# A change to a kernel

A Trainium2 kernel in raw Bass. Each change is traced through the code before it is run; then its result is given, and at the end why.

## The inputs

From the reference program:

~~~python
D_MODEL = 1024
BATCH = 1
SEQ = 256
DEPTH = 2
CHUNK = 64
HG_HEADS = 4
HG_DK = 128
HG_W = HG_HEADS * HG_DK
RET_HEADS = 4
RET_DK = 128
RET_DV = 256
RET_QK = RET_HEADS * RET_DK
RET_V = RET_HEADS * RET_DV
ML_HEADS = 4
ML_DK = 128
ML_DV = 256
ML_QK = ML_HEADS * ML_DK
ML_V = ML_HEADS * ML_DV
CONV_W = 4
D_FF = 4 * D_MODEL
EPS = 1e-6
GATE_CAP = 15.0
ROPE_BASE = 10000.0
N_EVEN = (DEPTH + 1) // 2
N_ODD = DEPTH // 2
EVEN_IN = 4 * HG_W + 2 * RET_QK + 2 * RET_V
EVEN_OUT = HG_W + RET_V
ODD_IN = 2 * ML_QK + 2 * ML_V + 2 * ML_HEADS
DEPTH_2 = 1
DN_HEADS = 4
DN_HEAD_DIM = 128
DN_WIDTH = DN_HEADS * DN_HEAD_DIM
DN_CONV = 4
DN_CHUNK = 64
MB_HEADS = 8
MB_HEAD_DIM = 64
MB_WIDTH = MB_HEADS * MB_HEAD_DIM
MB_BLOCK = 256
MB_TOPK = 3
MB_QCHUNK = 32
N_BRANCH = 2
IN_COLS = 4 * DN_WIDTH + 2 * DN_HEADS + 4 * MB_WIDTH + N_BRANCH * D_MODEL
NORM_EPS = 1e-6
_drawn_inputs = setup_inputs
def setup_inputs(seed=0):
    out = dict(first_inputs(seed))
    for name, value in second_inputs(seed + 1).items():
        if name != "x":
            out[name + "_2"] = value
    return out
def setup_inputs(seed=0):
    import zlib
    import numpy as np
    out = dict(_drawn_inputs(seed))
    spreads = {}
    factors = {'hg_lower_bound': 2.918,
     'od_conv_b': 7.428,
     'g_pre_2': 8.0,
     'g_post_2': 8.0,
     'a_log_2': 5.963,
     'dn_norm_g_2': 8.0}
    for name, (base, spread) in spreads.items():
        noise = np.random.default_rng([zlib.crc32(name.encode()), seed]).standard_normal(out[name].shape)
        drawn = base * np.exp(spread * noise) if base else spread * noise
        out[name] = jnp.asarray(drawn.astype(out[name].dtype))
    for name, factor in factors.items():
        out[name] = (out[name] * factor).astype(out[name].dtype)
    return out
~~~

## The kernel

This version passes the check below. Parts that the changes do not touch are left out, as marked.

~~~python
from contextlib import ExitStack
import numpy as np
import concourse.bass as bass
import concourse.mybir as mybir
from concourse.alu_op_type import AluOpType as ALU
F32 = mybir.dt.float32
F32R = mybir.dt.float32r
BF16 = mybir.dt.bfloat16
ACT = mybir.ActivationFunctionType
AX = mybir.AxisListType.X
P = 128
T = 256
TT = T // P
D = 1024
DC = D // P
EPS = 1e-6
H = 4
# ... lines 18 to 21 left out
SPLIT = 4
NEG = -1e30
def plan_tiles():
# ... lines 25 to 31 left out
    def rows(name, w, r0, n):
        for i in range(n // 256):
            tiles.append((name, "C", w, r0 + 256 * i, 0))
    columns = dict(hf=512, hq=0, hi=1024, hg=1536, rq=2048, rk=2560, rv0=3072, rv1=3584, rg0=4096, rg1=4608)
# ... lines 36 to 68 left out
TILES = plan_tiles()
FIRST = {}
LAST = {}
# ... lines 72 to 74 left out
    LAST[_t[0]] = _n + 1
# ... lines 76 to 88 left out
def plan_lin():
# ... lines 90 to 97 left out
            if ada_summed(l, i):
                out.append("*" + ada_summed(l, i))
        return out
# ... lines 101 to 107 stand in the diff
_LIN = plan_lin()
LIN = {name.lstrip("*"): n for n, name in enumerate(_LIN)}
SPECIAL = {name[1:]: n for n, name in enumerate([g for g in _LIN if g[0] == "*"])}
# ... lines 111 to 117 left out
def constants():
    f = np.float32
    s, t = np.arange(P)[:, None], np.arange(P)[None, :]
    ident = np.eye(P, dtype=f)
    ones = np.ones((P, P), f)
# ... lines 123 to 127 left out
    dk = 128
# ... lines 129 to 138 left out
    at, out = 0, {}
# ... lines 140 to 154 left out
NCOL = _at
ROWS = ["n0post", "n0mpost", "n1post", "n1mpost", "bgate", "gpost"]
O_AT = dict(q=0, k=1024, v=2048, og=4096, w=6144, pt=7680, rows=9216, junk=13568, pre=15616, y=0)
# ... lines 158 to 173 stand in the diff
        def sb(name, shape, dt=F32):
            return ctx.enter_context(nc.sbuf_tensor(name, shape, dt))
        def sem(name):
            return ctx.enter_context(nc.semaphore(name))
# ... lines 178 to 182 left out
        h_hi = sb("h_hi", [P, 12, T], F32R)
        h_lo = sb("h_lo", [P, 12, T], F32R)
# ... lines 185 to 191 left out
        stat = sb("stat", [P, 160])
        ada_col = sb("ada_col", [P, 16])
        gat = sb("gat", [P, 80])
# ... lines 195 to 201 stand in the diff
            return cst[0:rows_, C_AT[name][0]:C_AT[name][1]]
        ident, ones = const_of("ident"), const_of("ones")
        def gate(name, n=8):
            return gat[:, GATE[name]:GATE[name] + n]
# ... lines 206 to 213 left out
        def own_blocks(ap, b, at=None):
            c = 64 * b if at is None else at
            return ap[64 * b:64 * b + 64, :].rearrange("p (n t) -> p n t", n=8)[:, :, c:c + 64]
        def by_tile(ap):
            return ap.rearrange("p (t h) -> p t h", t=TT)
# ... lines 219 to 232 left out
        tile_used = sem("tile_used")
        lin_special = sem("lin_special")
# ... lines 235 to 247 left out
        xx_ready = sem("xx_ready")
        ht_ready = sem("ht_ready")
# ... lines 250 to 256 stand in the diff
        gates_done = sem("gates_done")
        z_gate = sem("z_gate")
# ... lines 259 to 261 left out
        crow_done = sem("crow_done")
# ... lines 263 to 267 left out
        rows_ready = sem("rows_ready")
        conv_ready = sem("conv_ready")
        taps_ready = sem("taps_ready")
# ... lines 271 to 275 left out
        l2_done = sem("l2_done")
        erow_ready = sem("erow_ready")
# ... lines 278 to 281 left out
        p_done = sem("p_done")
        p_copied = sem("p_copied")
# ... lines 284 to 290 stand in the diff
        u_done = sem("u_done")
        v_ready = sem("v_ready")
# ... lines 293 to 317 left out
            def after(s, n=1):
                seen[s.name] = seen.get(s.name, 0) + n
                eng.wait_ge(s, seen[s.name])
            return after
        def filled(eng, name):
            if name in SPECIAL:
                eng.wait_ge(lin_special, SPECIAL[name] + 1)
            else:
                eng.wait_ge(tile_used, ORDINAL[LAST[name]])
        def pair(name):
            return lin[LIN[name] % 2]
        def freed(name):
            return lin_free[LIN[name] % 2]
        def read_out(eng, name):
            eng.wait_ge(freed(name), LIN[name] // 2 + 1)
# ... lines 333 to 360 left out
        def _(pool):
            pool.wait_ge(x_loaded[1], 16)
            pool.dma_start(msk[:, :], masks).then_inc(s_even, 16)
# ... lines 364 to 371 stand in the diff
                        pool.wait_ge(v_conv, o)
                    pool.wait_ge(s_even, 32)
# ... lines 374 to 387 left out
                pool.dma_start(rowbuf[:, :], rows[i:i + 1, :].to_broadcast([P, D])).then_inc(s_row, 16)
        @block.tensor
        def _(pe):
            after = counter(pe)
            late = []
            def open_pair(name):
                g = LIN[name]
                if g >= 2:
                    pe.wait_ge(lin_free[g % 2], g // 2)
# ... lines 397 to 399 left out
            def passes(dst, st_hi, st_lo, mv_hi, mv_lo, first, last):
                pe.matmul(dst, st_hi, mv_hi, start=first, stop=False)
                pe.matmul(dst, st_hi, mv_lo, start=False, stop=False)
                return pe.matmul(dst, st_lo, mv_hi, start=False, stop=last)
            def project_feature_major(name, halves=(0, 1)):
                if 0 in halves:
                    open_pair(name)
                for i in halves:
                    hi, lo = split_tile(FIRST[name] + i)
# ... lines 409 to 414 left out
            def project_token_major(name, halves=(0, 1), token_tiles=(0, 1)):
                if 0 in halves:
                    open_pair(name)
                for i in halves:
                    hi, lo = split_tile(FIRST[name] + i)
# ... lines 420 to 466 left out
            def transposes(names, src, first=0, to=None):
                for i, name in enumerate(names):
# ... lines 469 to 473 left out
                    mm.then_inc(lin_special, 1)
                late.extend(((first if to is None else to) + 4 * i, name) for i, name in enumerate(names))
            def norm_in(names):
                for t in range(TT):
                    after(xn_ready)
                    for i, name in enumerate(names):
# ... lines 480 to 485 left out
                        if t == TT - 1:
                            mm.then_inc(lin_special, 1)
                late.extend((4 * i, name) for i, name in enumerate(names))
            def turned(t, b, names, done, scaled=False):
# ... lines 490 to 495 left out
                for k in range(4 * b, 4 * b + 4):
                    at = LEAD["xs"] + t * D + k * P
                    src = arena[:, at:at + P] if scaled else x[:, t, k * P:(k + 1) * P]
                    mm = pe.transpose(pair(names[t])[:, k * P:(k + 1) * P], src, ident)
                mm.then_inc(xt_done, 1)
            def lead(name, names, done, scaled=False):
                def products(i, t, ks):
                    hi, lo = split_tile(FIRST[name] + i)
# ... lines 504 to 522 left out
                    turned(1, 0, names, done)
                    products(1, 0, range(4))
                    turned(1, 1, names, done)
# ... lines 526 to 535 stand in the diff
                for c in range(4):
                    for t in range(TT):
                        at = c * T + t * P
                        z = LEAD["z"] + t * 512 + c * P
                        mm = pe.transpose(pair(name)[:, at:at + P], arena[:, z:z + P], ident)
                mm.then_inc(lin_special, 1)
# ... lines 542 to 570 left out
            def ada_sum(name):
# ... lines 572 to 578 left out
                mm.then_inc(lin_special, 1)
# ... lines 580 to 664 left out
            accumulate_rows("ev_out", lambda c: chunk((c + 8) % 12), True, True, {1: last_heads},
                            first_turned(("n0c0", "n0c1"), 0))
            mlp(0, first_turned(("n1a0", "n1a1"), 1))
# ... lines 668 to 677 stand in the diff
            def gate_sums():
                after(sp_ready)
                at = GATE_ACC["sum"]
                tri = const_of("causal")[:, 0:P]
                for t in range(TT):
                    o = acc[:, at + 4 * t:at + 4 * t + 4]
                    if t == 1:
                        pe.matmul(o, ones, gate("sp")[:, 0:4], start=True, stop=False)
                    mm = pe.matmul(o, tri, gate("sp")[:, 4 * t:4 * t + 4], start=t == 0, stop=True)
                mm.then_inc(cum_done, 1)
            def turned_columns(at, src):
                for t in range(TT):
# ... lines 690 to 699 stand in the diff
                open_pair(name)
                for h in range(H):
                    sel = ident[0:H, h:h + 1].to_broadcast([H, P])
                    mm = pe.matmul(pair(name)[:, h * n:(h + 1) * n], sel, row(w, base)[:, t0:t0 + n], start=True, stop=True)
                mm.then_inc(lin_special, 1)
# ... lines 705 to 712 left out
            turned_columns(GATE_ACC["row"], stat[:, 56:64]).then_inc(crow_done, 1)
# ... lines 714 to 744 left out
            mm.then_inc(lin_special, 1)
# ... lines 746 to 756 left out
            def at(name, n=P, off=0):
                return arena[:, S_AT[name] + off:S_AT[name] + off + n]
            def srow(i):
                return row(i, S_AT["rows"])
            def fill(name, half):
                (project_feature_major if name in ("dk", "dq", "dv", "bq", "bk") else project_token_major)(name, (half,))
            def sum_squares(src):
                after(l2_sq)
                for i in range(8):
                    for b in range(2):
# ... lines 767 to 777 stand in the diff
            lead_turned("dk")
            fill("dq", 0)
# ... lines 780 to 817 stand in the diff
            fillers = [(n, i) for n in ("bk", "bv", "bz", "gd0") for i in range(2)]
            fill(*fillers[0])
# ... lines 820 to 864 left out
            mm.then_inc(lin_special, 1)
# ... lines 866 to 958 left out
        def _(act):
# ... lines 960 to 962 left out
            def link(ins):
                steps[0] += 1
                ins.then_inc(act_step, 1)
                act.wait_ge(act_step, steps[0])
            def split_until(n):
                for j in range(split_next[0], min(n, n_tiles)):
                    if is_ada(j):
                        continue
                    o = ORDINAL[j]
                    act.wait_ge(loaded[j % RAW], 16 * (j // RAW + 1))
                    if o >= SPLIT:
                        act.wait_ge(tile_used, o - SPLIT + 1)
                    act.copy(w_hi[:, o % SPLIT, :], raw[:, j % RAW, :]).then_inc(hi_done, 1)
                split_next[0] = max(split_next[0], min(n, n_tiles))
            def ahead(name):
                split_until(past(name, 3))
# ... lines 979 to 997 left out
            def boundary(name, names, gain, bias=None):
# ... lines 999 to 1008 left out
                def h_part(t, b):
                    after(xt_done)
                    for k in range(4 * b, 4 * b + 4):
                        ins = act.activation(h_hi[:, k, t * P:(t + 1) * P], pair(names[t])[:, k * P:(k + 1) * P], ACT.Identity,
                                             scale=gain(k), bias=0.0 if bias is None else bias(k))
# ... lines 1014 to 1043 left out
            def lead_out(name, t, func, scaled=True):
# ... lines 1045 to 1051 left out
                act.activation(arena[:, z:z + 512], acc[:, t * 512:(t + 1) * 512], func,
                               scale=r_of(t) if scaled else 1.0).then_inc(z_out, 1)
# ... lines 1054 to 1058 left out
            def to_h(names, gain, bias=None, dst=h_hi, first=0):
                for i, name in enumerate(names):
                    filled(act, name)
                    for c in range(4):
                        k = first + 4 * i + c
                        ins = act.activation(dst[:, k, :], pair(name)[:, c * T:(c + 1) * T], ACT.Identity,
                                             scale=gain(k), bias=0.0 if bias is None else bias(k))
# ... lines 1066 to 1125 left out
            def copy_out(name, dst, func=ACT.Copy):
                ahead(name)
                filled(act, name)
                act.activation(dst.rearrange("p (t c) -> p t c", t=TT) if len(dst.shape) == 2 else dst,
                               pair(name)[:, :].rearrange("p (t c) -> p t c", t=TT), func).then_inc(freed(name), 1)
# ... lines 1131 to 1177 left out
            def row(i, base=O_AT["rows"]):
# ... lines 1179 to 1189 left out
            def scaled_out(name, dst, func=ACT.Copy):
# ... lines 1191 to 1194 left out
                ins.then_inc(freed(name), 1)
# ... lines 1196 to 1201 left out
            act.activation(gate("z", 16), gate("z", 16), ACT.Tanh, scale=1 / 15.0).then_inc(tanh_done, 1)
            copy_out("mq", arena[:, O_AT["pre"]:O_AT["pre"] + 1024])
            after(abs_ready)
            act.activation(gate("e"), gate("mag"), ACT.Exp, scale=-1.0).then_inc(exp_ready, 1)
# ... lines 1206 to 1214 left out
            act.wait_ge(cols_read, 1)
            act.activation(stat[:, 72:80], stat[:, 64:72], ACT.Exp).then_inc(exp_ready, 1)
# ... lines 1217 to 1219 left out
            act.activation(w, w, ACT.Exp, scale=-1.0).then_inc(w_exp_ready, 1)
# ... lines 1221 to 1234 left out
            def at(name, n=1024, off=0):
                return arena[:, S_AT[name] + off:S_AT[name] + off + n]
            def srow(i):
                return row(i, S_AT["rows"])
# ... lines 1239 to 1249 left out
            act.activation(gate("e"), gate("mag"), ACT.Exp, scale=-1.0).then_inc(exp_ready, 1)
            split_until(LAST["dk"] + 4)
            conv_silu(S_AT["k"])
            act.wait_ge(silu_ready, 3)
# ... lines 1254 to 1279 stand in the diff
            act.wait_ge(v_conv, 3)
            silu(S_AT["v"])
            copy_out("bq", at("bq"))
            filled(act, "dvt")
            for i in range(8):
                ins = act.activation(at("vb", P, i * P), pair("dvt")[:, i * P:(i + 1) * P], ACT.Copy, scale=stat[:, 128 + i:129 + i])
            ins.then_inc(freed("dvt"), 1)
# ... lines 1287 to 1292 left out
            for l in range(2, 8):
                split_until(LAST["bq"] + 3 + l)
                after(p_done)
                if l < 7:
                    act.copy(at("Pm", 512), acc[:, 0:512]).then_inc(p_copied, 1)
                else:
                    act.copy(low("Pm", 1), acc[64:P, 0:512]).then_inc(p_copied, 1)
# ... lines 1300 to 1303 left out
            act.activation(at("wt", 512), acc[:, 512:1024], ACT.Copy, scale=-1.0).then_inc(wt_ready, 1)
            after(s_done)
            act.copy(at("S", 512), acc[:, 1024:1536]).then_inc(wt_ready, 1)
# ... lines 1307 to 1319 left out
            for g in range(3):
                filled(act, f"bt{g}")
                act.copy(at("pt", 1024, g * 1024), pair(f"bt{g}")[:, :]).then_inc(freed(f"bt{g}"), 1)
# ... lines 1323 to 1332 left out
        def _(dve):
# ... lines 1334 to 1336 left out
            def link(ins):
                steps[0] += 1
                ins.then_inc(dve_step, 1)
                dve.wait_ge(dve_step, steps[0])
            def split_until(n):
                for j in range(split_next[0], min(n, n_tiles)):
                    r = raw[:, j % RAW, :]
                    if is_ada(j):
                        i, part = int(TILES[j][0][3:]), TILES[j][4] // 512
                        dve.wait_ge(loaded[j % RAW], 16 * (j // RAW + 1))
                        if i >= 2 and part == 0:
                            dve.wait_ge(lin_special, SPECIAL[f"ada{i - 2}"] + 1)
                        a = ada_acc[:, i % 2, :]
                        for k in range(4):
                            w = r[:, k * 512:(k + 1) * 512]
                            ck = stat[:, 48 + 4 * part + k:49 + 4 * part + k]
                            if part == 0 and k == 0:
                                link(dve.tensor_scalar(a, w, ck, None, ALU.mult))
                            elif k < 3:
                                link(dve.scalar_tensor_tensor(a, w, ck, a, ALU.mult, ALU.add))
                            else:
                                dve.scalar_tensor_tensor(a, w, ck, a, ALU.mult, ALU.add).then_inc(tile_split, 1)
                                dve.wait_ge(tile_split, j + 1)
                        continue
                    o = ORDINAL[j]
                    dve.wait_ge(hi_done, o + 1)
                    hi = w_hi[:, o % SPLIT, :]
                    dve.tensor_tensor(w_lo[:, j % RAW, :], r, hi.bitcast(F32), ALU.subtract).then_inc(tile_split, 1)
                split_next[0] = max(split_next[0], min(n, n_tiles))
            def ahead(name):
                split_until(past(name, 3))
            def root(n, width):
                after(ss_ready)
                dve.tensor_scalar(stat[:, 16:16 + n], stat[:, 0:n], 1.0 / width, EPS, ALU.mult, ALU.add).then_inc(ms_ready, 1)
                after(sd_ready)
                link(dve.reciprocal(stat[:, 0:n], stat[:, 32:32 + n]))
            def after_squares(t):
                after(ss_ready)
                dve.tensor_scalar(stat[:, 16 + t:17 + t], stat[:, 2 * t:2 * t + 1], stat[:, 2 * t + 1:2 * t + 2], EPS * D,
                                  ALU.add, ALU.add).then_inc(ms_ready, 1)
# ... lines 1377 to 1383 left out
            def scales_in(t):
                after(ss_ready)
                tile_root(t)
                dve.tensor_scalar(arena[:, t * P:(t + 1) * P], ident, stat[:, 8 + t:9 + t], None, ALU.mult).then_inc(xn_ready, 1)
            def to_h(names, gain, bias=None, dst=(h_hi, h_lo), first=0):
                for i, name in enumerate(names):
                    for c in range(4):
# ... lines 1391 to 1393 left out
                        src = pair(name)[:, c * T:(c + 1) * T]
                        hi = dst[0][:, k, :].bitcast(F32)
                        lo = dst[1][:, k, :]
# ... lines 1397 to 1402 left out
                    ins.then_inc(freed(name), 1)
# ... lines 1404 to 1408 left out
            def updated(t):
                for c in range(2):
                    x_half = x[:, t, c * 512:(c + 1) * 512]
                    dve.scalar_tensor_tensor(x_half, gained(t, c), stat[:, 8 + t:9 + t], x_half, ALU.mult, ALU.add).then_inc(x_done, 1)
# ... lines 1413 to 1419 left out
            def boundary(name, names, gain, bias=None):
                row = rowbuf[:, :]
                def x_mean(t):
                    after(xx_ready, 2)
                    dve.tensor_scalar(stat[:, 18 + t:19 + t], stat[:, 4 + 2 * t:5 + 2 * t], stat[:, 5 + 2 * t:6 + 2 * t], EPS * D,
                                      ALU.add, ALU.add).then_inc(ms_ready, 1)
                def x_scale(t):
                    after(sd_ready)
# ... lines 1428 to 1439 stand in the diff
                    after(ht_hi)
                    ks = range(4 * b, 4 * b + 4)
                    def of(part, k):
                        return part[:, k, t * P:(t + 1) * P]
                    def src(k):
# ... lines 1445 to 1457 left out
                    ins.then_inc(ht_ready if b == 0 else freed(names[t]), 1)
# ... lines 1459 to 1498 left out
            def gate_weights(name):
                after(wg_hi_ready)
                w = col(name, 0, 64).rearrange("p (k m) -> p k m", k=DC)
                dve.tensor_tensor(wg_lo, w, wg_hi.bitcast(F32), ALU.subtract).then_inc(wg_ready, 1)
# ... lines 1503 to 1566 left out
            def keep(l):
# ... lines 1568 to 1578 left out
                src = acc[:, a:a + 512].rearrange("p (n t) -> p n t", n=8)
# ... lines 1580 to 1618 left out
            def scaled_heads(width, dst, heads, gate=None):
                for t in range(TT):
                    for h in heads:
                        i = t * H + h
                        src = acc[:, i * width:(i + 1) * width]
# ... lines 1624 to 1660 left out
            def mlp(l):
                ahead(f"up{l}_0")
                every = arena[:, LEAD["r"]:LEAD["r"] + T].rearrange("p (o t) -> p o t", o=1).to_broadcast([P, 4, T])
                for i in range(8):
# ... lines 1665 to 1671 left out
                    if i > 0:
                        filled(dve, name)
                        at = 8192 + (i % 2) * 1024
                        dve.scalar_tensor_tensor(arena[:, at:at + 1024].rearrange("p (c t) -> p c t", c=4),
                                                 pair(name)[:, :].rearrange("p (c t) -> p c t", c=4), 0.0, every,
                                                 ALU.max, ALU.mult).then_inc(freed(name), 1)
# ... lines 1678 to 1686 left out
            def ada_columns(i):
                filled(dve, f"ada{i}")
                p = pair(f"ada{i}")[:, 0:4]
                if i < 2:
                    dve.tensor_tensor(ada_col[:, 4 * i:4 * i + 4], p, col("bshift", 4 * i, 4), ALU.add).then_inc(freed(f"ada{i}"), 1)
                else:
                    j = 4 * (i - 2)
                    dst = ada_col[:, 8 + j:12 + j]
                    dve.tensor_tensor(dst, p, col("bscale", j, 4), ALU.add).then_inc(freed(f"ada{i}"), 1)
# ... lines 1696 to 1702 left out
            def row(i, base=O_AT["rows"]):
                return arena[0:H, base + i * T:base + (i + 1) * T]
            def conv(name, pre, dst, weight, chunk, taps=4):
                read_out(dve, name)
                for j in reversed(range(taps)):
                    o = taps - 1 - j
                    for b in range(4):
                        src = arena[:, pre + b * T:pre + (b + 1) * T - o]
# ... lines 1711 to 1719 left out
            def rest_of_log1p():
# ... lines 1721 to 1726 left out
                link(dve.tensor_scalar(sp, q2, 1.0 / 17, None, ALU.mult))
                for i in range(7, 0, -1):
                    link(dve.scalar_tensor_tensor(sp, sp, 1.0 / (2 * i + 1), q2, ALU.add, ALU.mult))
# ... lines 1730 to 1745 stand in the diff
            link(dve.tensor_scalar(by_tile(gate("src")), th[:, :, 4:8], -15.0, None, ALU.mult))
            magnitude()
            conv("mq", O_AT["pre"], O_AT["q"], "convw", 0)
            rest_of_log1p()
            dve.engine_nop().then_inc(sp_ready, 1)
            split_until(LAST["mq"] + 5)
            after(cum_done)
            link(dve.tensor_copy(gate("sum"), acc[:, GATE_ACC["sum"]:GATE_ACC["sum"] + 8]))
            dve.scalar_tensor_tensor(by_tile(stat[:, 56:64]), th[:, :, 0:4], 15.0, by_tile(gate("sum")), ALU.mult, ALU.add).then_inc(c_gate, 1)
# ... lines 1755 to 1758 left out
            dve.tensor_tensor(pre.rearrange("p (c t) -> p c t", c=4), pair("mk")[:, :].rearrange("p (c t) -> p c t", c=4), every,
                              ALU.mult).then_inc(freed("mk"), 1)
# ... lines 1761 to 1763 left out
            dve.tensor_tensor_scan(row(8), row(5), acc[0:H, GATE_ACC["row"]:GATE_ACC["row"] + T], 0.0, ALU.mult, ALU.max).then_inc(crow_ready, 1)
            split_until(LAST["mv0"] + 3)
            after(cols_done)
            dve.tensor_tensor(stat[:, 64:72], gate("sum"), acc[:, GATE_ACC["m"]:GATE_ACC["m"] + 8], ALU.subtract).then_inc(cols_read, 1)
            filled(dve, "mrow")
            w3 = arena[:, O_AT["w"]:O_AT["w"] + 1536].rearrange("p (h t) -> p h t", h=H)
            for h in range(H):
                src = pair("mrow")[:, h * T:(h + 1) * T]
                dve.tensor_scalar(w3[:, h, 0:T], src, stat[:, 56 + h:57 + h], 0.0, ALU.subtract, ALU.max)
                ins = dve.tensor_scalar(w3[:, h, T:T + P], src[:, P:T], stat[:, 60 + h:61 + h], 0.0, ALU.subtract, ALU.max)
            ins.then_inc(freed("mrow"), 1)
            read_out(dve, "mrow")
            dve.engine_nop().then_inc(w_diff_ready, 1)
# ... lines 1777 to 1786 left out
            dve.tensor_copy(stat[:, 80:88], pair("mden")[:, 0:8]).then_inc(freed("mden"), 1)
# ... lines 1788 to 1794 left out
            dve.tensor_scalar(stat[:, 16:24], stat[:, 16:24], 1.0 / 256, EPS, ALU.mult, ALU.add).then_inc(ms_ready, 1)
# ... lines 1796 to 1815 left out
            boundary("down1_7", ("n2a0", "n2a1"), lambda k: ada_col[:, 8 + k:9 + k], lambda k: ada_col[:, k:k + 1])
            def at(name, n=1024, off=0):
                return arena[:, S_AT[name] + off:S_AT[name] + off + n]
            def srow(i):
# ... lines 1820 to 1828 stand in the diff
            conv("dk", S_AT["pre"], S_AT["k"], "convd", 4)
            rest_of_log1p()
            ealog = gate("ealog", 4).rearrange("p (o h) -> p o h", o=1).to_broadcast([P, TT, 4])
            dve.scalar_tensor_tensor(by_tile(gate("sum")), by_tile(gate("sp")), -1.0, ealog, ALU.mult, ALU.mult).then_inc(sp_ready, 1)
            split_until(LAST["dk"] + 4)
            def over_blocks(m):
                return m.rearrange("p (o t) -> p o t", o=1).to_broadcast([P, 8, P])
            def lengths(reads):
                after(cols_done)
                dve.tensor_scalar(stat[:, 16:24], acc[:, 0:8], EPS, None, ALU.add).then_inc(cols_read, 1)
# ... lines 1839 to 1852 stand in the diff
                                        ALU.mult, ALU.add))
            g, less, whole, rest = (srow(i).rearrange("p (t a m) -> p t a m", t=TT, a=2) for i in (7, 8, 9, 2))
            def end(a):
                return g[:, :, a, 63:64].to_broadcast([H, TT, 64])
# ... lines 1857 to 1859 left out
            link(dve.tensor_tensor(whole[:, :, 1, :], g[:, :, 1, :], end(0), ALU.add))
            for a in range(2):
# ... lines 1862 to 1879 stand in the diff
                    for a in range(2):
                        c = h * T + t * P + a * 64
                        j = 96 + (a * TT + t) * H + h
                        ins = dve.tensor_scalar(at("D", 64, c), pair("drow")[:, c:c + 64], stat[:, j:j + 1], 0.0, ALU.subtract, ALU.min)
# ... lines 1884 to 1889 stand in the diff
                dve.tensor_scalar(at("kbg", P, h * P), pair("dkt")[:, i * P:(i + 1) * P], stat[:, 136 + h:137 + h], None, ALU.mult)
                ins = dve.tensor_scalar(at("ke", P, h * P), pair("dkt")[:, h * P:(h + 1) * P], stat[:, 112 + h:113 + h], None, ALU.mult)
            ins.then_inc(freed("dkt"), 1)
            read_out(dve, "dkt")
            dve.engine_nop().then_inc(kbg_ready, 1)
# ... lines 1895 to 1897 left out
            dve.tensor_tensor(at("qg", 512).rearrange("p (h t) -> p h t", h=H), q3,
                              pair("deg")[:, 0:512].rearrange("p (h t) -> p h t", h=H), ALU.mult).then_inc(freed("deg"), 1)
            read_out(dve, "deg")
            dve.engine_nop().then_inc(qg_ready, 1)
# ... lines 1902 to 1905 left out
            link(dve.tensor_tensor(at("at"), at("D"), at("beta"), ALU.mult))
            after(sc_done)
            dve.tensor_tensor(at("qk"), at("D"), acc[:, 1024:2048], ALU.mult)
            dve.tensor_tensor(at("at"), at("at"), acc[:, 0:1024], ALU.mult).then_inc(at_ready, 1)
# ... lines 1910 to 1912 left out
            dve.tensor_tensor(y8, over_blocks(ident), y8, ALU.subtract).then_inc(Y_ready, 1)
# ... lines 1914 to 1933 left out
            dve.tensor_tensor(at("grow"), pair("gate")[:, :], rowbuf[:, :], ALU.add).then_inc(freed("gate"), 1)
# ... lines 1935 to 1940 left out
            for g in range(2):
                after(bs_done)
                dve.scalar_tensor_tensor(at("s", 1536, g * 1536).rearrange("p (h t) -> p h t", h=4), sc[:, :, 0:384], 64 ** -0.5,
                                         blk, ALU.mult, ALU.add).then_inc(bs_ready, 1)
# ... lines 1945 to 1951 left out
            def gated(i, gate):
# ... lines 1953 to 1957 left out
                else:
                    own = acc[:, i * 1024:(i + 1) * 1024].rearrange("p (t c) -> p t c", t=TT)
                    link(dve.tensor_tensor(sig, own, sig, ALU.mult))
                    dve.tensor_tensor(mix, mix, sig, ALU.add).then_inc(mix_ready, 1)
# ... lines 1962 to 1987 left out
def _host_layout(i):
# ... lines 1989 to 2032 left out
    rows = np.stack([g[0, 1], g[0, 3], g[1, 1], g[1, 3], b[2 * D:], np.asarray(i["g_post_2"][0])])
# ... lines 2034 to 2046 left out
~~~

## The check

Each version is built for the chip and then run in the instruction-level simulator with its race detector on. The run must end, and the outputs must be finite and agree with the reference within bounds. A version can fail by a data race, a semaphore race, a deadlock, NaN or inf, wrong values, a read of memory that it has not written, or a refusal by the build. The simulator fills memory that was never written with NaN and refuses most reads of bytes that still belong to an earlier tile.

## Change 1, to the kernel above

~~~diff
--- before.py
+++ after.py
@@ -101,7 +101,7 @@
     g += mlp(0)
     g += ["n1a0", "n1a1", "*mq", "mk", "mv0", "mv1", "*mrow", "mo0", "*mden", "mo1", "*y1a", "*y1b"]
     g += mlp(1)
-    g += ["n2a0", "n2a1", "*dk", "dq", "dz", "*dkn", "dv", "*dqn", "*dbeta", "*drow", "*dkt", "bq",
+    g += ["n2a0", "n2a1", "*dk", "dq", "dz", "dv", "*drow", "*dbeta", "*dkt", "bq",
           "*deg", "*dvt", "bk", "bv", "bz", "gd0", "*gate", "gd1", "*dyt", "*bt0", "*bt1", "*bt2",
           "gm0", "*by", "gm1", "*byt", "*y2a", "*y2b"]
     return g
@@ -158,16 +158,16 @@
 S_AT = dict(k=0, q=1024, v=2048, bq=3072, qg=4096, vb=5120, D=6144, at=7168, X=8192, Y=9216, Pm=10240, am=11264,
             qk=13312, z=14336, rows=15360,
             pre=10240,
-            sqk=9216, sqq=8192, dia=6144, beta=8192,
+            sqk=9216, sqq=8192, beta=8192,
             kbg=4608, ke=16640, v0=8192, v1=8704, S=10240, wt=10752,
             bk=1024, bv=2048, bz=0, grow=15360, sig_gd0=7168, sig_gd1=6144,
             ydn=11264, s=8192, pt=11264, ymb=7168, mix=4096, sig_gm0=8192, sig_gm1=9216)
 ARENA = 17920
 E_AT = dict(qs=0, k=1024, b=2048, D=3072, Z0=4096, Z1=5120, scd=6144, sco=7168, vhg=7680, rq=8704, rk=9728,
             ghg=10752, rv=11776, gret=13824, swap_rq=13824, swap_rk=14848, even=15872, y=0, pt=3072, junk=4608)
-LEAD = dict(xs=8192, bias=4096, z=11264, diag=17408, r=17664)
+LEAD = dict(xs=8192, bias=4096, z=11264, r=17664)
 GATE = dict(z=0, src=16, mag=24, e=32, q=40, q2=48, sp=56, sum=64, ealog=72)
-GATE_ACC = dict(z=1536, sum=1552, m=1568, row=1664, brow=1024)
+GATE_ACC = dict(z=1536, sum=1568, m=1584, row=1664)
 SUMS = ["ev_out", "down0_7", "od_out", "down1_7", "out"]
 def build(nc, weights, cols, rows, const, const_even, masks, x_in, out, stop=None):
     with ExitStack() as ctx:
@@ -195,7 +195,8 @@
         arena = sb("arena", [P, ARENA])
         lin = [ctx.enter_context(nc.psum_tensor(f"lin{i}", [P, 1024], F32)) for i in range(2)]
         acc = ctx.enter_context(nc.psum_tensor("acc", [P, 2048], F32))
-        wg_hi, wg_lo = (h[:, 8, 0:64].rearrange("p (k m) -> p k m", k=DC) for h in (h_hi, h_lo))
+        wg = h_hi[:, 8, 0:128].rearrange("p (k a m) -> p k a m", k=DC, a=2)
+        wg_hi, wg_lo = wg[:, :, 0, :], wg[:, :, 1, :]
         def col(name, i=0, n=1, rows_=P):
             return colbuf[0:rows_, COL[name] + i:COL[name] + i + n]
         def const_of(name, rows_=P):
@@ -250,7 +251,6 @@
         lead_done = sem("lead_done")
         z_out = sem("z_out")
         r_done = sem("r_done")
-        rd_ready = sem("rd_ready")
         rb_done = sem("rb_done")
         r_ready = sem("r_ready")
         tanh_done = sem("tanh_done")
@@ -284,7 +284,8 @@
         lv_done = sem("lv_done")
         X_ready = sem("X_ready")
         Y_ready = sem("Y_ready")
-        diag_ready = sem("diag_ready")
+        length_ready = sem("length_ready")
+        norm_done = sem("norm_done")
         cols_done = sem("cols_done")
         cols_read = sem("cols_read")
         half_done = sem("half_done")
@@ -364,8 +365,8 @@
             pool.dma_start(arena[:, E_AT["even"]:E_AT["even"] + CE_W], const_even).then_inc(s_even, 16)
             for i in range({"even": 1, "mlp0": 2, "odd": 3, "mlp1": 4}.get(stop, 6)):
                 if i == 5:
-                    pool.wait_ge(taps_ready, 1)
                     for o in range(1, 4):
+                        pool.wait_ge(taps_ready, 1 + o)
                         at = S_AT["pre"] + (o - 1) * 1024
                         v, tap = (arena[:, a:a + 1024].rearrange("p (b t) -> p b t", b=4) for a in (S_AT["v"], at))
                         pool.tensor_tensor(v[:, :, o:T], v[:, :, o:T], tap[:, :, 0:T - o], ALU.add).then_inc(v_conv, 1)
@@ -526,10 +527,13 @@
                 products(1, 0, range(4, 8)).then_inc(lead_done, 1)
                 products(0, 1, range(8)).then_inc(tile_used, 1)
                 products(1, 1, range(8)).then_inc(tile_used, 1)
+            def column_as_row(out, j):
+                return pe.transpose(out, stat[:, j:j + 1].to_broadcast([P, P]), ident)
             def broadcast_r():
-                after(rd_ready)
-                pe.matmul(acc[:, 1024:1024 + T], ones, arena[:, LEAD["diag"]:LEAD["diag"] + T],
-                          start=True, stop=True).then_inc(rb_done, 1)
+                after(r_done, 2)
+                for t in range(TT):
+                    mm = column_as_row(acc[:, 1024 + t * P:1024 + (t + 1) * P], 10 + t)
+                mm.then_inc(rb_done, 1)
             def lead_turned(name):
                 after(z_out, 2)
                 open_pair(name)
@@ -668,10 +672,11 @@
             def gates():
                 after(wg_ready)
                 for t in range(TT):
-                    at = GATE_ACC["z"] + 8 * t
+                    at = GATE_ACC["z"] + 16 * t
                     for k in range(DC):
-                        h = [part[:, k, t * P:(t + 1) * P] for part in (h_hi, h_lo)]
-                        mm = passes(acc[:, at:at + 8], *h, wg_hi[:, k, :], wg_lo[:, k, :], k == 0, k == DC - 1)
+                        hi, lo = (part[:, k, t * P:(t + 1) * P] for part in (h_hi, h_lo))
+                        pe.matmul(acc[:, at:at + 16], hi, wg[:, k, :, :], start=k == 0, stop=False)
+                        mm = pe.matmul(acc[:, at:at + 8], lo, wg_hi[:, k, :], start=False, stop=k == DC - 1)
                 mm.then_inc(gates_done, 1)
             def row(i, base=O_AT["rows"]):
                 return arena[0:H, base + i * T:base + (i + 1) * T]
@@ -690,10 +695,10 @@
                     o = at + t * P
                     mm = pe.transpose(acc[0:H, o:o + P], src[:, 4 * t:4 * t + 4], ident)
                 return mm
-            def to_columns(which, base):
+            def to_columns(which, base, first=0):
                 for i, w in enumerate(which):
                     for t in range(TT):
-                        at = (i * TT + t) * H
+                        at = first + (i * TT + t) * H
                         mm = pe.transpose(acc[:, at:at + H], row(w, base)[:, t * P:(t + 1) * P], ident[0:H, 0:H])
                 mm.then_inc(cols_done, 1)
             def to_all_partitions(name, w, t0=0, n=T, base=O_AT["rows"]):
@@ -767,11 +772,22 @@
                         mm = pe.matmul(acc[64 * b:64 * b + 64, i:i + 1], at(src, 64, i * P + 64 * b), ones[:, 0:1],
                                        start=True, stop=True)
                 mm.then_inc(cols_done, 1)
-            def inverse_lengths(name):
+            def inverse_lengths():
+                after(length_ready)
+                for i in range(8):
+                    mm = column_as_row(acc[:, 1024 + i * P:1024 + (i + 1) * P], i)
+                mm.then_inc(norm_done, 1)
+            def head_transposes(name, src):
                 open_pair(name)
-                after(diag_ready)
-                for i in range(8):
-                    mm = pe.matmul(pair(name)[:, i * P:(i + 1) * P], ones, at("dia", P, i * P), start=True, stop=True)
+                for t in range(TT):
+                    for h in range(H):
+                        i = t * H + h
+                        mm = pe.transpose(pair(name)[:, i * P:(i + 1) * P], at(src, P, h * T + t * P), ident)
+                mm.then_inc(lin_special, 1)
+            def columns_as_rows(name, columns):
+                open_pair(name)
+                for i, j in enumerate(columns):
+                    mm = column_as_row(pair(name)[:, i * P:(i + 1) * P], j)
                 mm.then_inc(lin_special, 1)
             lead("dk", ("n2a0", "n2a1"), 3, True)
             gates()
@@ -780,38 +796,32 @@
             fill("dq", 1)
             sum_squares("sqk")
             after(sp_ready)
-            turned_columns(GATE_ACC["brow"], stat[:, 128:136])
             turned_columns(GATE_ACC["row"], gate("sum")).then_inc(crow_done, 1)
             fill("dz", 0)
-            inverse_lengths("dkn")
+            after(rows_ready)
+            inverse_lengths()
             fill("dz", 1)
             fill("dv", 0)
+            after(erow_ready)
+            to_columns((7, 8, 4, 3), S_AT["rows"], 512)
             after(cols_read)
             sum_squares("sqq")
+            after(cols_read)
+            columns_as_rows("drow", [96 + t * H + h for h in range(H) for t in range(TT)])
             fill("dv", 1)
-            inverse_lengths("dqn")
-            after(erow_ready)
+            after(l2_done)
+            inverse_lengths()
+            columns_as_rows("dbeta", [128 + t * H + h for h in range(H) for t in range(TT)])
+            head_transposes("dkt", "k")
             after(cols_read)
-            to_columns((7, 8, 4, 3), S_AT["rows"])
-            to_all_partitions("dbeta", 0, base=S_AT["rows"])
-            to_all_partitions("drow", 7, base=S_AT["rows"])
-            after(cols_read)
-            after(l2_done, 2)
+            after(l2_done)
             for i in range(8):
                 k = at("k", P, i * P)
                 pe.matmul(acc[:, i * P:(i + 1) * P], k, k, start=True, stop=True)
                 mm = pe.matmul(acc[:, 1024 + i * P:1024 + (i + 1) * P], k, at("q", P, i * P), start=True, stop=True)
             mm.then_inc(sc_done, 1)
-            def head_transposes(name, src):
-                open_pair(name)
-                for t in range(TT):
-                    for h in range(H):
-                        i = t * H + h
-                        mm = pe.transpose(pair(name)[:, i * P:(i + 1) * P], at(src, P, h * T + t * P), ident)
-                mm.then_inc(lin_special, 1)
-            head_transposes("dkt", "k")
             fill("bq", 0)
-            to_all_partitions("deg", 3, P, P, base=S_AT["rows"])
+            columns_as_rows("deg", [124 + h for h in range(H)])
             fill("bq", 1)
             after(silu_ready, 3)
             head_transposes("dvt", "v")
@@ -1254,26 +1264,29 @@
             act.activation(at("sqk"), at("k"), ACT.Square).then_inc(l2_sq, 1)
             copy_out("dq", at("pre", 1024, 1024))
             root_lengths()
-            after(crow_done, 2)
-            act.copy(srow(0), acc[0:H, GATE_ACC["brow"]:GATE_ACC["brow"] + T])
             split_until(LAST["dq"] + 4)
+            ahead("dz")
+            act.wait_ge(rows_ready, 1)
+            act.activation(srow(3), srow(9), ACT.Exp)
+            act.activation(srow(4), srow(2), ACT.Exp).then_inc(erow_ready, 1)
+            copy_out("dz", at("z"), ACT.Silu)
             conv_silu(S_AT["q"])
             act.wait_ge(silu_ready, 4)
             act.activation(at("sqq"), at("q"), ACT.Square).then_inc(l2_sq, 1)
-            copy_out("dz", at("z"), ACT.Silu)
-            act.wait_ge(rows_ready, 1)
-            act.activation(srow(3), srow(9), ACT.Exp)
-            act.activation(srow(4), srow(2), ACT.Exp).then_inc(erow_ready, 1)
             root_lengths()
             split_until(LAST["dz"] + 4)
             copy_out("dv", at("pre", 1024, 2048))
-            filled(act, "dbeta")
-            act.copy(at("beta"), pair("dbeta")[:, :]).then_inc(freed("dbeta"), 1)
-            for o in (0, 1, 2, 3):
+            read_out(act, "dv")
+            def taps(o):
                 for b in range(4):
                     d = at("v", T, b * T) if o == 0 else at("pre", T, (o - 1) * 1024 + b * T)
                     ins = act.activation(d, at("pre", T, 2048 + b * T), ACT.Copy, scale=col("convd", (8 + b) * 4 + 3 - o))
-            ins.then_inc(taps_ready, 1)
+                ins.then_inc(taps_ready, 1)
+            taps(0)
+            filled(act, "dbeta")
+            act.copy(at("beta"), pair("dbeta")[:, :]).then_inc(freed("dbeta"), 1)
+            for o in range(1, 4):
+                taps(o)
             after(w_diff_ready)
             act.activation(at("D"), at("D"), ACT.Exp).then_inc(w_exp_ready, 1)
             split_until(LAST["dv"] + 4)
@@ -1428,12 +1441,7 @@
                     r = stat[:, 10 + t:11 + t]
                     dve.reciprocal(r, stat[:, 34 + t:35 + t]).then_inc(r_done, 1)
                     after(r_done)
-                    if bias is None:
-                        at = LEAD["diag"] + t * P
-                        ins = dve.tensor_scalar(arena[:, at:at + P], ident, r, None, ALU.mult)
-                        if t == 1:
-                            ins.then_inc(rd_ready, 1)
-                    else:
+                    if bias is not None:
                         at = LEAD["xs"] + t * D
                         dve.tensor_scalar(arena[:, at:at + D], x[:, t, :], r, None, ALU.mult).then_inc(xn_ready, 1)
                 def h_part(t, b):
@@ -1730,16 +1738,21 @@
                 link(dve.scalar_tensor_tensor(sp, sp, 1.0, q, ALU.add, ALU.mult))
                 link(dve.tensor_scalar(q2, gate("src"), 0.0, None, ALU.max))
                 link(dve.scalar_tensor_tensor(sp, sp, 2.0, q2, ALU.mult, ALU.add))
+            def add_gate_parts():
+                parts = acc[:, GATE_ACC["z"]:GATE_ACC["z"] + 32].rearrange("p (t a m) -> p t a m", t=TT, a=2)
+                z = by_tile(gate("z", 16))
+                link(dve.tensor_copy(z, parts[:, :, 1, :]))
+                link(dve.tensor_tensor(z, parts[:, :, 0, :], z, ALU.add))
             def magnitude():
                 src = gate("src")
                 dve.scalar_tensor_tensor(gate("mag"), src, -1.0, src, ALU.mult, ALU.max).then_inc(abs_ready, 1)
             link(dve.memset(row(5), 1.0))
             split_until(LAST["mq"] + 3)
             after(gates_done)
+            add_gate_parts()
             for t in range(TT):
-                at = GATE_ACC["z"] + 8 * t
-                ins = dve.scalar_tensor_tensor(gate("z", 16)[:, 8 * t:8 * t + 8], acc[:, at:at + 8], stat[:, 10 + t:11 + t],
-                                               col("gateb", 0, 8), ALU.mult, ALU.add)
+                z = gate("z", 16)[:, 8 * t:8 * t + 8]
+                ins = dve.scalar_tensor_tensor(z, z, stat[:, 10 + t:11 + t], col("gateb", 0, 8), ALU.mult, ALU.add)
             ins.then_inc(z_gate, 1)
             after(tanh_done)
             th = by_tile(gate("z", 16))
@@ -1820,9 +1833,10 @@
                 return row(i, S_AT["rows"])
             ahead("dk")
             after(gates_done)
+            add_gate_parts()
             z16 = by_tile(gate("z", 16))
             bias = col("dtb", 0, 8).rearrange("p (o h) -> p o h", o=1).to_broadcast([P, TT, 8])
-            dve.tensor_tensor(z16, by_tile(acc[:, GATE_ACC["z"]:GATE_ACC["z"] + 16]), bias, ALU.add).then_inc(z_gate, 1)
+            dve.tensor_tensor(z16, z16, bias, ALU.add).then_inc(z_gate, 1)
             dve.wait_ge(z_gate, 2)
             link(dve.tensor_copy(by_tile(gate("src")), z16[:, :, 4:8]))
             magnitude()
@@ -1839,14 +1853,10 @@
                 dve.wait_ge(cols_read, reads)
                 dve.engine_nop().then_inc(ms_ready, 1)
                 after(sd_ready)
-                link(dve.reciprocal(stat[:, 0:8], stat[:, 32:40]))
-                r8 = stat[:, 0:8].rearrange("p (n o) -> p n o", o=1).to_broadcast([P, 8, P])
-                dve.tensor_tensor(at("dia").rearrange("p (n t) -> p n t", n=8), over_blocks(ident), r8, ALU.mult).then_inc(diag_ready, 1)
-            def normalised(name, dst, scale):
-                filled(dve, name)
-                dve.scalar_tensor_tensor(at(dst), at(dst), scale, pair(name)[:, :], ALU.mult, ALU.mult).then_inc(freed(name), 1)
-                read_out(dve, name)
-                dve.engine_nop().then_inc(l2_done, 1)
+                dve.reciprocal(stat[:, 0:8], stat[:, 32:40]).then_inc(length_ready, 1)
+            def normalised(dst, scale):
+                after(norm_done)
+                dve.scalar_tensor_tensor(at(dst), at(dst), scale, acc[:, 1024:2048], ALU.mult, ALU.mult).then_inc(l2_done, 1)
             lengths(2)
             after(crow_done)
             link(dve.tensor_tensor_scan(srow(7), const_of("reset", H), acc[0:H, GATE_ACC["row"]:GATE_ACC["row"] + T], 0.0,
@@ -1862,18 +1872,15 @@
                 ins = dve.tensor_tensor(rest[:, :, a, :], end(1), less[:, :, a, :], ALU.subtract)
             ins.then_inc(rows_ready, 1)
             ahead("dq")
+            split_until(LAST["dq"] + 4)
             conv("dq", S_AT["pre"] + 1024, S_AT["q"], "convd", 0)
-            normalised("dkn", "k", 1.0)
-            split_until(LAST["dq"] + 4)
             ahead("dz")
-            lengths(3)
-            split_until(LAST["dz"] + 4)
-            ahead("dv")
+            normalised("k", 1.0)
             after(cols_done)
-            dve.tensor_copy(stat[:, 96:128], acc[:, 0:32]).then_inc(cols_read, 1)
-            dve.wait_ge(cols_read, 4)
+            dve.tensor_copy(stat[:, 96:128], acc[:, 512:544]).then_inc(cols_read, 1)
+            dve.wait_ge(cols_read, 3)
             link(dve.tensor_tensor(stat[:, 136:140], stat[:, 124:128], stat[:, 132:136], ALU.mult))
-            normalised("dqn", "q", 128 ** -0.5)
+            lengths(4)
             filled(dve, "drow")
             for h in range(H):
                 for t in range(TT):
@@ -1884,6 +1891,9 @@
             ins.then_inc(freed("drow"), 1)
             read_out(dve, "drow")
             dve.engine_nop().then_inc(w_diff_ready, 1)
+            split_until(LAST["dz"] + 4)
+            normalised("q", 128 ** -0.5)
+            ahead("dv")
             filled(dve, "dkt")
             for h in range(H):
                 i = H + h
~~~

### Trace

1. The hunks in order.
- `plan_lin`: `dkn` and `dqn` go; `drow` now precedes `dbeta`.
- Offsets: `dia` and `diag` go. `GATE_ACC` becomes z 1536, sum 1568, m 1584, row 1664, without brow.
- `wg` is one interleaved view of `h_hi[:, 8, 0:128]`.
- Semaphores: `rd_ready` and `diag_ready` out, `length_ready` and `norm_done` in.
- Pool: waits `taps_ready` 2, 3, 4.
- PE: `column_as_row`; `broadcast_r` waits `r_done` by 2; `gates` uses a 16-column product; `to_columns` gets `first`; inverse lengths go to `acc[:, 1024:2048]`; the delta-rule sequence is reordered.
- ACT: row exps and the dz copy move up; `srow(0)` copy goes; taps are split.
- DVE: diagonals go; `add_gate_parts` is new; `normalised` reads `acc`; `lengths(3)` becomes `lengths(4)`; the order changes.

2. Gate weights. `wg_lo` now lies in `h_hi[:, 8]` instead of `h_lo[:, 8]`. Could DVE write it while PE still reads old chunk 8? `gate_weights` starts with `after(wg_hi_ready)`, which follows ACT's write to the same chunk. ACT's own guard is left out, but it had to cover chunk 8 for `wg_hi` already. For k, `wg[:, k, :, :]` is 16 adjacent elements, hi then lo. The output `[P,16]` has the same element count. Whether the builder objects to two free dims against one is not printed.

3. Gate products. At t=0 the output is 1536..1551, at t=1 it is 1552..1567. Each k does hi×(hi|lo) on 16 columns, then lo×hi on the first 8. The `start` at t=1 clears bank 3's bits, but t=0 is finished, and the Trainium skill's PSUM page says bits are cleared, not data. Columns 8..15 are not addressed by the product with `stop`; that page says `last_mm` has no observable effect on hardware. `parts[:, :, 1, :]` is hi×lo, and adding part 0 completes the sum. Each DVE operation has one PSUM input, and both are linked. Sum 1568..1575, m 1584..1591 and row 1664..1919 do not overlap z.

4. Column as row. `transpose(out, in, ident)` gives `in.T @ identity`. With `in[p, i] = stat[p, j]`, `out[i, p] = stat[p, j]`, on every partition. That equals ones × diagonal. SBUF fp32 in, PSUM fp32 out is legal, and a zero-step operand already feeds PE as `sel`.

5. `broadcast_r`. Each boundary increments `r_done` at t=0 and t=1, each with the reciprocal. The old `rd_ready` came once for each boundary without bias, so one `after(r_done, 2)` matches each. The bias boundary, `down1_7`, is last and leads with `scaled` True, so its extra two cannot upset an earlier count. Other PE uses of `r_done` are not printed.

6. PSUM pairs. Order is dk, dq, dz, dv, drow, dbeta, dkt, bq, deg, dvt. PE opens dv, then drow, then finishes dv half 1; dv and drow have opposite parity. drow needs dz freed (`copy_out("dz")`), dbeta needs dv, dkt needs drow, bq needs dbeta, deg needs dkt. The `lin_special` increments come as drow, dbeta, dkt, deg, dvt, the order of `SPECIAL`. Two names are removed, so later parity is unchanged.

7. Columns counters. DVE increments `cols_read` in the odd layer to 1. Then `lengths(2)` gives 2, the copy of 512:544 gives 3 (its wait is 3), `lengths(4)` gives 4. The old three PE waits had to be 2, 3, 4 to protect `acc[:, 0:8]`. Now 2 guards the overwrite by sqq, 3 guards drow's read of `stat[:, 96:104]`, 4 guards the score products. `cols_done` comes as sqk, rows, sqq, and DVE consumes it in that order.

8. Banks. Is `to_columns` in the bank DVE is reading? `lengths(2)` reads bank 0 and rows go to bank 1. sqq writes bank 0 while DVE may copy bank 1: separate banks. `inverse_lengths` writes banks 2 and 3; DVE's scan of `row` in bank 3 is finished, because PE has `after(rows_ready)`. The second call has `after(l2_done)` after the k read. Scores wait for `l2_done` again and `cols_read` 4. No overlap remains.

9. Indices. drow uses `96 + t*H + h` for h then t: row 7, placed at h*T+t*P. dbeta uses `128 + t*H + h`, matching `stat[:, 128 + i]`. deg uses 124+h: entry 3, t=1, since 96+(3*2+1)*4=124. `stat[:, 0:8]` block i scales block i of `k` or `q`, as `sum_squares` numbered it. `srow(0)` has no printed reader left.

10. DVE reading its own writes. `normalised` no longer makes DVE wait. Can `qg` read stale `q`? PE waits for the second `l2_done` before scores and then produces deg; `qg` uses `pair("deg")`, whose `filled` is in left-out lines. With it, the write is ordered. `dkt` likewise follows `l2_done` 1 on PE. Overwriting `stat[:, 0:8]` follows `norm_done`, after PE's reads.

11. Taps. `taps(0)` gives 1, then 2, 3, 4; Pool waits 2, 3, 4 for o=1, 2, 3. At o=1 it needs v and tap 1, both complete. o=3 writes 12288..13311 in place over its source, after the other taps. ACT's source is protected by the new `read_out(act, "dv")`. Tap 2 overwrites the dq staging at 11264, read by DVE's conv, which `conv_silu(S_AT["q"])` follows. Beta at 8192 overwrites sqq, and dbeta follows PE's sum of sqq.

12. Deadlock. ACT's `ahead("dz")` comes before `rows_ready`. `past` is left out; if it ends three tiles past dz, SPLIT 4 needs dz's first tile used. PE does `fill("dz", 0)` before its rows wait, with both dz tiles split by `LAST["dk"] + 4`. DVE reaches `rows_ready` with only ACT's first `root_lengths`. Then DVE splits dz+2 tiles, giving dv 0 and dv 1. PE passes k lengths, dz 1, dv 0, `erow_ready`, columns. ACT copies dz, makes sqq; PE sums it; DVE finishes `lengths(4)`, ACT's second root serving it. PE's drow and dv 1 need nothing later. q lengths wait `length_ready`, already given; dbeta waits ACT's dv copy, which waits only dv 1. ACT then gets dbeta before taps 1..3, and PE never waits for those before dbeta. bq tiles are split by `ahead("dz")` and `split_until(LAST["dz"] + 4)`. No cycle appears.

13. Early z copy. `copy_out("dz", at("z"))` writes 14336..15359. Rows begin at 15360, pre ends at 13312, the lead regions end below or start above. Nothing printed still reads there.

14. No fault follows from the printed lines. The riskiest access is the move of inverse lengths into banks 2 and 3, over the row sums; `after(rows_ready)` closes it for k, and `after(l2_done)` for q. Residual risk lies in hidden counters and the builder's view of the 16-column product. The forecast is a pass.

Verdict before the run: it passes the check (chance of passing: 82 in 100).

### Result

The version passed the check. It also gave the right result on a Trainium2 chip.

## Why change 1 passed

A near version failed with a data race:

~~~text
RaceCondition: Single-core race (core 0)
READ(arena) without proper synchronization with prior op WRITE(arena) which is Activation instruction #389, but this READ is only synchronized with Activation instructions through #385.
Prior Instruction I-7191 : ACT Activation wait:S[tile_used]>=114 out=[dt.float32@arena_set+12288:[[17920, 128], [1, 1024]]] in=[dt.float32@lin0_set:[[1024, 128], [1, 1024]], 0, 1, 0] func=ActivationFunctionType.Copy  update:S[lin_free0]++1
[cut]
~~~

From that version to this one:

~~~diff
--- before.py
+++ after.py
@@ -1277,4 +1277,5 @@
             split_until(LAST["dz"] + 4)
             copy_out("dv", at("pre", 1024, 2048))
+            read_out(act, "dv")
             def taps(o):
                 for b in range(4):
~~~

The easiest place to break is the new early `taps(0)`. Its four activations read `at("pre", T, 2048 + b * T)`, words 12288 to 13311 of `arena`, just after `copy_out("dv", at("pre", 1024, 2048))` writes them on the same engine.

Before the change, `filled(act, "dbeta")` stood between. PE opens `dbeta` only once `lin_free` shows `dv` freed, because the two share a pair, so that wait implied that the copy had completed. Moving `taps(0)` ahead of it takes this cover away.

`read_out(act, "dv")` replaces it: ACT waits on `freed("dv")`, the semaphore that the copy itself increments.

The near version differs only by that line. Its message names the write: `out=[dt.float32@arena_set+12288:[[17920, 128], [1, 1024]]]`, instruction #389, update `lin_free0`, with the reader synchronized only through #385. The reader is cut off; it is likely the first activation of `taps(0)`.

The message gives the rule that a read needs synchronization with the earlier write's completion; that this holds even on the same engine follows from the repair, a wait by ACT on its own copy. The Trainium skill's VectorE page measures stale same-engine reads, including a ScalarE accumulator output used as the next op's `scale`. The near version on a chip: not run.

The trace in hindsight. The forecast was right. Step 11 decided it: "ACT's source is protected by the new `read_out(act, "dv")`". It did not say that the moved `filled(act, "dbeta")` had given that cover before, and step 14 ranked the inverse lengths in banks 2 and 3 as riskier.



Step 2 rested on the left-out ACT guard of chunk 8 and on an unprinted builder rule for the 16-column product, step 10 on a left-out `filled` for `deg`, and step 12 on the left-out `past`. The pass settles that the build takes the product and that this version neither deadlocks nor races in the simulator. The separate chip run gave the right result.

To carry over. When a block is moved ahead of a semaphore wait, check whether that wait also ordered the block's reads after an earlier write by the same engine, and look for a wait on that write's own completion.
